# A change to a kernel

A Trainium2 kernel in Tile for eight cores. Each change is traced through the code before it is run; then its result is given, and at the end why.

## The inputs

From the reference program:

~~~python
D_MODEL = 1024
BATCH = 1
SEQ = 1024
DEPTH = 1
HEAD_DIM = 64
SB_HEADS = 8
DIFF_HEADS = 4
SB_WIDTH = SB_HEADS * HEAD_DIM
DIFF_QK_WIDTH = DIFF_HEADS * 2 * HEAD_DIM
DIFF_V_WIDTH = DIFF_HEADS * 2 * HEAD_DIM
N_BRANCHES = 2
IN_WIDTH = 3 * SB_WIDTH + 2 * DIFF_QK_WIDTH + DIFF_V_WIDTH + N_BRANCHES * D_MODEL
D_FF = 4 * D_MODEL
BLOCK_Q = 128
ROPE_THETA = 10000.0
LN_EPS = 1e-5
RMS_EPS = 1e-5
DEEPNORM_ALPHA = (2.0 * DEPTH) ** 0.25
DEEPNORM_BETA = (8.0 * DEPTH) ** -0.25
kernel_name = "hybrid_stickbreak_diffattn_gated_deepnorm"
_drawn_inputs = setup_float32
def setup_float32(seed: int = 0) -> dict:
    key = jax.random.key(0)
    ks = jax.random.split(key, 17)
    f32 = jnp.float32
    def dense(k, shape, fan_in, gain=1.0):
        return jax.random.normal(k, shape, f32) * (fan_in ** -0.5) * gain
    x = jax.random.normal(ks[0], (BATCH, SEQ, D_MODEL), f32)
    w_in = dense(ks[1], (DEPTH, D_MODEL, IN_WIDTH), D_MODEL)
    col_gain = np.ones((IN_WIDTH,), np.float32)
    col_gain[2 * SB_WIDTH:3 * SB_WIDTH] = DEEPNORM_BETA
    v_b_start = 3 * SB_WIDTH + 2 * DIFF_QK_WIDTH
    col_gain[v_b_start:v_b_start + DIFF_V_WIDTH] = DEEPNORM_BETA
    w_in = w_in * jnp.asarray(col_gain)
    w_branch_a = dense(ks[2], (DEPTH, SB_WIDTH, D_MODEL), SB_WIDTH, DEEPNORM_BETA)
    w_branch_b = dense(ks[3], (DEPTH, DIFF_V_WIDTH, D_MODEL), DIFF_V_WIDTH, DEEPNORM_BETA)
    w_out = dense(ks[4], (DEPTH, D_MODEL, D_MODEL), D_MODEL, DEEPNORM_BETA)
    lambda_q1 = 0.1 * jax.random.normal(ks[5], (DEPTH, HEAD_DIM), f32)
    lambda_k1 = 0.1 * jax.random.normal(ks[6], (DEPTH, HEAD_DIM), f32)
    lambda_q2 = 0.1 * jax.random.normal(ks[7], (DEPTH, HEAD_DIM), f32)
    lambda_k2 = 0.1 * jax.random.normal(ks[8], (DEPTH, HEAD_DIM), f32)
    subln_gain = 1.0 + 0.02 * jax.random.normal(ks[9], (DEPTH, 2 * HEAD_DIM), f32)
    ln1_gain = 1.0 + 0.02 * jax.random.normal(ks[10], (DEPTH, D_MODEL), f32)
    ln1_bias = 0.02 * jax.random.normal(ks[11], (DEPTH, D_MODEL), f32)
    w_ff1 = dense(ks[12], (DEPTH, D_MODEL, D_FF), D_MODEL, DEEPNORM_BETA)
    w_ff2 = dense(ks[13], (DEPTH, D_FF, D_MODEL), D_FF, DEEPNORM_BETA)
    ln2_gain = 1.0 + 0.02 * jax.random.normal(ks[14], (DEPTH, D_MODEL), f32)
    ln2_bias = 0.02 * jax.random.normal(ks[15], (DEPTH, D_MODEL), f32)
    return {"x": x, "w_in": w_in, "w_branch_a": w_branch_a, "w_branch_b": w_branch_b, "w_out": w_out,
            "lambda_q1": lambda_q1, "lambda_k1": lambda_k1, "lambda_q2": lambda_q2, "lambda_k2": lambda_k2,
            "subln_gain": subln_gain, "ln1_gain": ln1_gain, "ln1_bias": ln1_bias,
            "w_ff1": w_ff1, "w_ff2": w_ff2, "ln2_gain": ln2_gain, "ln2_bias": ln2_bias}
def setup_float32(seed=0):
    import zlib
    import numpy as np
    out = dict(_drawn_inputs(seed))
    spreads = {}
    factors = {'lambda_q1': 200.0,
     'lambda_k1': 5.066,
     'lambda_q2': 7.383,
     'lambda_k2': 8.0,
     'subln_gain': 27.045,
     'ln1_gain': 8.082,
     'ln1_bias': 7.798,
     'ln2_gain': 23.935,
     'ln2_bias': 23.699,
     'w_branch_a': 2.901}
    for name, (base, spread) in spreads.items():
        noise = np.random.default_rng([zlib.crc32(name.encode()), seed]).standard_normal(out[name].shape)
        drawn = base * np.exp(spread * noise) if base else spread * noise
        out[name] = __import__('jax').numpy.asarray(drawn.astype(out[name].dtype))
    for name, factor in factors.items():
        out[name] = (out[name] * factor).astype(out[name].dtype)
    return out
def setup_inputs():
    return {k: jnp.asarray(v).astype(jnp.bfloat16) for k, v in setup_float32(0).items()}
~~~

## The kernel

This version passes the check below.

~~~python
import math
import numpy as np
import ml_dtypes
from concourse import bass, mybir
from concourse.libnrt import CoreAddress, get_dma_mask_from_physical
from concourse.replica_groups import logical_to_physical_core_id
_ALL = ("core_a", "core_b", "hbm")
BF = mybir.dt.bfloat16
F32 = mybir.dt.float32
ACT = mybir.ActivationFunctionType
ALU = mybir.AluOpType
AX = mybir.AxisListType
ALPHA = 2.0 ** 0.25
EPS = 1e-5
LAM_INIT = 0.8 - 0.6 * math.exp(0.0)
NEG = -1.0e30
def input_shard_spec():
    return {}
def _route(arm, rank):
    phys = logical_to_physical_core_id(arm.logical - arm.logical % 8 + rank, arm.node_id_4)
    to = CoreAddress.from_physical(phys)
    return to.pnc, to.rid, get_dma_mask_from_physical(arm.pa.phys, phys)
def _arrivals(arm):
    me = arm.pa.phys
    total = 0
    for rank in range(8):
        if rank != arm.logical % 8:
            src = logical_to_physical_core_id(arm.logical - arm.logical % 8 + rank, arm.node_id_4)
            total += bin(get_dma_mask_from_physical(src, me)).count("1")
    return total
def _consts():
    i = np.arange(128)
    ident = np.eye(128)
    k, q = i[:, None], i[None, :]
    m_strict = np.where(k < q, 0.0, NEG)
    m_incl = np.where(k <= q, 0.0, NEG)
    ntri = np.where(k >= q, -1.0, 0.0)
    nstr = np.where(k < q, -1.0, 0.0)
    perm = np.zeros((128, 128))
    for h in (0, 64):
        for m in range(32):
            perm[h + m + 32, h + m] = -1.0
            perm[h + m, h + m + 32] = 1.0
    a_hi = float(ml_dtypes.bfloat16(ALPHA))
    mats = np.stack([ident, m_strict, m_incl, ntri, nstr, perm, a_hi * ident, (ALPHA - a_hi) * ident], axis=1)
    inv = 10000.0 ** (-np.arange(0, 64, 2, dtype=np.float32) / np.float32(64))
    ang = np.arange(1024, dtype=np.float32)[None, :] * inv.astype(np.float32)[:, None]
    cos, sin = np.cos(ang), np.sin(ang)
    cs = np.stack([np.concatenate([cos, cos, cos, cos]), np.concatenate([sin, sin, sin, sin])], axis=1)
    cs[:64] *= 0.125
    return mats.astype(ml_dtypes.bfloat16), cs.astype(ml_dtypes.bfloat16)
class Tri:
    def __init__(self, tile):
        self.tile = tile
    def __getitem__(self, key):
        _, b, q = key
        at = 1024 * b - 64 * b * (b - 1) - 128 * b
        return self.tile[:, at + q.start:at + q.stop]
def kernel(tc, ins, outs):
    nc = tc.nc
    out = outs[0]
    groups = [list(range(8))]
    mats_np, cs_np = _consts()
    mats_d = nc.inline_tensor(mats_np, name="own_mats")
    cs_d = nc.inline_tensor(cs_np, name="own_cossin")
    x_d = ins["x"][0]
    win_d = ins["w_in"][0]
    pid_s = nc.sync.partition_id()
    pid_a = nc.scalar.partition_id()
    sync_dep = mybir.DependencyInfo(mybir.DependencyClass.Sync, mybir.DependencyReason.DATA)
    def kp(ap):
        return ap.rearrange("(t p) c -> p t c", p=128)
    bulk = []
    def load(out, in_):
        d = nc.sync.dma_start(out=out, in_=in_)
        if len(bulk) >= 3:
            tc.add_manual_dep(d.ins, bulk[-3].ins.name, sync_dep, reason="pace")
        bulk.append(d)
    with (
        tc.sbuf_pool(name="pers", bufs=1) as pers,
        tc.sbuf_pool(name="share", bufs=1) as share,
        tc.sbuf_pool(name="late", bufs=1) as late,
        tc.psum_pool(name="ps", bufs=1) as ps,
        tc.manual_schedule(engines={mybir.EngineType.PE, mybir.EngineType.Activation, mybir.EngineType.DVE}),
    ):
        mats = pers.tile([128, 8, 128], BF, name="mats")
        ident = mats[:, 0, :]
        xrow = pers.tile([128, 1024], BF, name="xrow")
        wbra = share.tile([128, 4, 1024], BF, name="wbra", offset=0)
        wbrb = share.tile([128, 4, 1024], BF, name="wbrb", offset=8192)
        wout = share.tile([128, 8, 1024], BF, name="wout", offset=16384)
        wff1 = pers.tile([128, 8, 4096], BF, name="wff1")
        wff2a = pers.tile([128, 4, 1024], BF, name="wff2a")
        lnp = pers.tile([128, 4, 1024], BF, name="lnp")
        lncol = pers.tile([128, 2, 8], BF, name="lncol")
        lncol_f = pers.tile([128, 2, 8], F32, name="lncol_f")
        sublg = pers.tile([128, 1], BF, name="sublg")
        sublg_f = pers.tile([128, 1], F32, name="sublg_f")
        lam4 = pers.tile([128, 4, 64], BF, name="lam4")
        lamt = pers.tile([128, 8], F32, name="lamt")
        lamp = pers.tile([128, 2, 64], F32, name="lamp")
        mhalf = pers.tile([128, 4], F32, name="mhalf")
        nc.gpsimd.memset(mhalf[:], -0.5)
        g_send = [pers.tile([128, 8, 128], BF, name=f"g_send{g}") for g in range(2)]
        g_recv = [pers.tile([128, 8, 128], BF, name=f"g_recv{g}") for g in range(2)]
        ya_send = pers.tile([128, 8, 64], BF, name="ya_send")
        ya_recv = pers.tile([128, 8, 64], BF, name="ya_recv")
        yd_send = pers.tile([128, 8, 128], BF, name="yd_send")
        yd_recv = pers.tile([128, 8, 128], BF, name="yd_recv")
        xT = late.tile([128, 8, 1024], BF, name="xT", offset=0)
        wG = late.tile([128, 8, 256], BF, name="wG", offset=16384)
        coll_cm = tc.collective(replica_groups=groups, shared_outs=[g_recv[0][:], g_recv[1][:], yd_recv[:], ya_recv[:]], sems=4)
        coll = coll_cm.__enter__()
        def a2a(n, dst, src):
            inc = coll.remote_dma_broadcast_einops(dst[:], src[:], remote_sem=coll.sems[n], rearrange="R p S f -> S p R f")
            coll.wait_inc(coll.sems[n], inc, acquire=[dst[:]])
        def mm(shape=(128, 512), dtype=F32):
            return ps.tile(list(shape), dtype, name="mm", tag="mm", bufs=6)
        with tc.sbuf_pool(name="ph1", bufs=1) as p1:
            wA = p1.tile([128, 8, 256], BF, name="wA")
            wV = p1.tile([128, 8, 192], BF, name="wV")
            sq2 = p1.tile([128, 1024], BF, name="sq2")
            skA = p1.tile([128, 1024], BF, name="skA")
            kz = p1.tile([128, 1024], BF, name="kz")
            dq = p1.tile([128, 1024], BF, name="dq")
            dk = p1.tile([128, 1024], BF, name="dk")
            vv = p1.tile([128, 8, 193], BF, name="vv")
            cs = p1.tile([128, 2, 1024], BF, name="cs")
            draw = p1.tile([128, 1024], BF, name="draw")
            dt1 = p1.tile([128, 512], BF, name="dt1")
            dt2 = p1.tile([128, 512], BF, name="dt2")
            m2 = p1.tile([128, 2, 8], F32, name="m2")
            negmb = p1.tile([128, 8], BF, name="negmb")
            rl = p1.tile([128, 8], F32, name="rl")
            st = p1.tile([128, 16], F32, name="st")
            px_cm = tc.sbuf_pool(name="px", bufs=1)
            px = px_cm.__enter__()
            x_sb = px.tile([128, 8, 1024], BF, name="x_sb")
            nc.vector.memset(kz[64:128, :], 0.0)
            nc.gpsimd.memset(dq[64:128, :], 0.0)
            nc.gpsimd.memset(dk[64:128, :], 0.0)
            nc.gpsimd.memset(dk[64:65, :], 1.0)
            nc.vector.memset(vv[:, :, 192:193], 1.0)
            def wcol(pid, base, w):
                return kp(win_d[:, bass.ds(pid * w + base, w)])
            def xload(i):
                nc.sync.dma_start(out=x_sb[:, i, :], in_=x_d[i * 128:(i + 1) * 128, :])
            nc.scalar.dma_start(out=mats[:, 0:1, :], in_=mats_d[:, 0:1, :])
            nc.scalar.activation(out=rl[:, 0:1], in_=mhalf[:, 0:1], func=ACT.Softplus)
            for i in range(4):
                xload(i)
            nc.sync.dma_start(out=wA[:, :, 0:64], in_=wcol(pid_s, 0, 64))
            nc.sync.dma_start(out=wA[:, :, 64:128], in_=wcol(pid_s, 512, 64))
            xload(4)
            nc.sync.dma_start(out=wA[:, :, 128:192], in_=wcol(pid_s, 1536, 64))
            nc.sync.dma_start(out=wA[:, :, 192:256], in_=wcol(pid_s, 2048, 64))
            for i in range(5, 8):
                xload(i)
            nc.sync.dma_start(out=mats[:, 1:8, :], in_=mats_d[:, 1:8, :])
            nc.sync.dma_start(out=cs[:], in_=cs_d[:])
            nc.sync.dma_start(out=wV[:, :, 0:64], in_=wcol(pid_s, 1024, 64))
            nc.sync.dma_start(out=wV[:, :, 64:192], in_=kp(win_d[:, bass.ds((pid_s // 2) * 128 + 2560, 128)]))
            nc.sync.dma_start(out=wG[:], in_=wcol(pid_s, 3072, 256))
            for n, nm in enumerate(("lambda_q1", "lambda_k1", "lambda_q2", "lambda_k2")):
                nc.sync.dma_start(out=lam4[:, n, :], in_=ins[nm][0:1, :].broadcast_to([128, 64]))
            nc.sync.dma_start(out=sublg[:], in_=ins["subln_gain"].rearrange("o d -> d o"))
            nc.sync.dma_start(out=lncol[:, 0, :], in_=ins["ln1_gain"][0].rearrange("(t p) -> p t", p=128))
            nc.sync.dma_start(out=lncol[:, 1, :], in_=ins["ln1_bias"][0].rearrange("(t p) -> p t", p=128))
            nc.sync.dma_start(out=xrow[:], in_=x_d[bass.ds(pid_s * 128, 128), :])
            wb, wa, wo, w1, w2 = (kp(ins[nm][0]) for nm in ("w_branch_b", "w_branch_a", "w_out", "w_ff1", "w_ff2"))
            for dst, src in ((wbrb, wb), (wbra, wa)):
                for c in range(2):
                    load(dst[:, 2 * c:2 * c + 2, :], src[:, 2 * c:2 * c + 2, :])
            for c in range(4):
                load(wout[:, 2 * c:2 * c + 2, :], wo[:, 2 * c:2 * c + 2, :])
            for c in range(16):
                load(wff1[:, :, c * 256:(c + 1) * 256], w1[:, :, c * 256:(c + 1) * 256])
            for n, nm in enumerate(("ln1_gain", "ln1_bias", "ln2_gain", "ln2_bias")):
                load(lnp[:, n, :], ins[nm][0:1, :].broadcast_to([128, 1024]))
            for c in range(2):
                load(wff2a[:, 2 * c:2 * c + 2, :], w2[:, 2 * c:2 * c + 2, :])
            def xpose(i):
                tp = mm((128, 8, 128), BF)
                for t in range(8):
                    nc.tensor.transpose(tp[:, t, :], x_sb[:, i, t * 128:(t + 1) * 128], ident)
                if i not in (5, 7):
                    nc.vector.tensor_copy(out=xT[:, :, i * 128:(i + 1) * 128], in_=tp[:])
                else:
                    nc.scalar.copy(out=xT[:, :, i * 128:(i + 1) * 128], in_=tp[:])
            def proj_s(h):
                hs = slice(h * 512, (h + 1) * 512)
                pa = mm()
                for t in range(8):
                    nc.tensor.matmul(pa[:], wA[:, t, 0:128], xT[:, t, hs], start=t == 0, stop=t == 7)
                nc.scalar.activation(out=sq2[0:64, hs], in_=pa[0:64, :], func=ACT.Copy, scale=0.125)
                nc.vector.tensor_copy(out=kz[0:64, hs], in_=pa[64:128, :])
                nc.vector.tensor_copy(out=skA[0:64, hs], in_=pa[64:128, :])
                nc.scalar.activation(out=sq2[64:128, hs], in_=pa[0:64, :], func=ACT.Copy, scale=0.125)
                if h == 0:
                    nc.vector.tensor_scalar(out=skA[64:128, 0:384], in0=pa[64:128, 128:512], scalar1=-1.0, scalar2=None, op0=ALU.mult)
                else:
                    nc.vector.tensor_scalar(out=skA[64:128, 384:896], in0=pa[64:128, :], scalar1=-1.0, scalar2=None, op0=ALU.mult)
            def proj_d(h):
                hs = slice(h * 512, (h + 1) * 512)
                pd = mm()
                for t in range(8):
                    nc.tensor.matmul(pd[:], wA[:, t, 128:256], xT[:, t, hs], start=t == 0, stop=t == 7)
                nc.scalar.copy(out=draw[:, hs], in_=pd[:])
            def rope(h):
                hs = slice(h * 512, (h + 1) * 512)
                pr = mm()
                nc.tensor.matmul(pr[:], mats[:, 5, :], draw[:, hs], start=True, stop=True)
                nc.vector.tensor_tensor(out=dt1[:], in0=draw[:, hs], in1=cs[:, 0, hs], op=ALU.mult)
                nc.vector.tensor_tensor(out=dt2[:], in0=pr[:], in1=cs[:, 1, hs], op=ALU.mult)
                nc.vector.tensor_tensor(out=dq[0:64, hs], in0=dt1[0:64, :], in1=dt2[0:64, :], op=ALU.add)
                nc.vector.tensor_tensor(out=dk[0:64, hs], in0=dt1[64:128, :], in1=dt2[64:128, :], op=ALU.add)
            def cols(b, h):
                return max(128 * b, 512 * h), 512 * (h + 1)
            def pass_a(b, h):
                lo, hi = cols(b, h)
                n = hi - lo
                diag = lo == 128 * b
                z = mm()
                nc.tensor.matmul(z[:, 0:n], kz[:, 128 * b:128 * b + 128], sq2[:, lo:hi], start=True, stop=not diag)
                if diag:
                    nc.tensor.matmul(z[:, 0:128], ident, mats[:, 1, :], start=False, stop=True)
                nc.scalar.activation(out=sp[:, b, lo:hi], in_=z[:, 0:n], func=ACT.Softplus)
            def pass_1(i, c):
                n = min(512, 128 * (i + 1) - 512 * c)
                last = 512 * c + n == 128 * (i + 1)
                zz = mm()
                nc.tensor.matmul(zz[:, 0:n], dq[:, i * 128:(i + 1) * 128], dk[:, 512 * c:512 * c + n], start=True, stop=not last)
                if last:
                    nc.tensor.matmul(zz[:, n - 128:n], mats[:, 2, :], ident, start=False, stop=True)
                nc.vector.tensor_reduce(out=m2[:, c, i:i + 1], in_=zz[:, 0:n], axis=AX.X, op=ALU.max, negate=True)
            def rowmax_a(h):
                fs = slice(4 * h, 4 * h + 4)
                if h == 0:
                    nc.vector.tensor_copy(out=negmb[:, fs], in_=m2[:, 0, fs])
                else:
                    nc.vector.tensor_tensor(out=negmb[:, fs], in0=m2[:, 0, fs], in1=m2[:, 1, fs], op=ALU.min)
            def rowmax_b(h):
                mr = mm()
                for i in range(4):
                    nc.tensor.matmul(mr[64:65, i * 128:(i + 1) * 128], negmb[:, 4 * h + i:4 * h + i + 1], ident, start=True, stop=True, tile_position=(0, 64))
                nc.vector.tensor_copy(out=dq[64:65, h * 512:(h + 1) * 512], in_=mr[64:65, :])
            def values(i):
                pv = mm()
                for t in range(8):
                    nc.tensor.matmul(pv[:, 0:192], xT[:, t, i * 128:(i + 1) * 128], wV[:, t, :], start=t == 0, stop=t == 7)
                nc.vector.tensor_copy(out=vv[:, i, 0:192], in_=pv[:, 0:192])
            P = [ps.tile([128, 512], F32, name=f"P{h}", tag=f"acc{h}", bufs=1) for h in range(2)]
            def chain(b, h):
                lo, hi = cols(b, h)
                base = 512 * h
                diag = lo == 128 * b
                first = diag and hi - lo == 128
                if not first:
                    plo, _ = cols(b + 1, h)
                    nc.tensor.matmul(P[h][:, plo - base:512], mats[:, 4, :], sp[:, b + 1, plo:hi], start=False, stop=False, skip_group_check=True)
                    nc.tensor.matmul(P[h][:, plo - base:512], skA[:, 128 * b:128 * b + 128], sq2[:, plo:hi], start=False, stop=True, skip_group_check=True)
                if diag:
                    nc.tensor.matmul(P[h][:, lo - base:lo - base + 128], kz[:, 128 * b:128 * b + 128], sq2[:, lo:lo + 128], start=first, stop=False, skip_group_check=True)
                nc.tensor.matmul(P[h][:, lo - base:512], mats[:, 3, :], sp[:, b, lo:hi], start=False, stop=True, skip_group_check=True)
                nc.scalar.activation(out=aT[:, b, lo:hi], in_=P[h][:, lo - base:512], func=ACT.Exp)
                if diag:
                    nc.gpsimd.affine_select(out=aT[:, b, lo:lo + 128], in_=aT[:, b, lo:lo + 128], pattern=[[1, 128]], compare_op=ALU.is_gt, fill=0.0, base=0, channel_multiplier=-1)
            def pass_2(b, h):
                lo, hi = cols(b, h)
                n = hi - lo
                diag = lo == 128 * b
                z = mm()
                nc.tensor.matmul(z[:, 0:n], dk[:, 128 * b:128 * b + 128], dq[:, lo:hi], start=True, stop=not diag)
                if diag:
                    nc.tensor.matmul(z[:, 0:128], ident, mats[:, 2, :], start=False, stop=True)
                nc.scalar.activation(out=pT[:, b, lo:hi], in_=z[:, 0:n], func=ACT.Exp)
            def av_d(i):
                po = mm()
                for b in range(i + 1):
                    nc.tensor.matmul(po[:, 0:129], pT[:, b, i * 128:(i + 1) * 128], vv[:, b, 64:193], start=b == 0, stop=b == i)
                nc.vector.reciprocal(out=rl[:, i:i + 1], in_=po[:, 128:129])
                nc.vector.tensor_scalar(out=yd_send[:, i, :], in0=po[:, 0:128], scalar1=rl[:, i:i + 1], scalar2=None, op0=ALU.mult)
            def av_s(h):
                po = mm((128, 4, 64))
                for j in range(4):
                    i = 4 * h + j
                    for b in range(i + 1):
                        nc.tensor.matmul(po[:, j, :], aT[:, b, i * 128:(i + 1) * 128], vv[:, b, 0:64], start=b == 0, stop=b == i)
                nc.scalar.copy(out=ya_send[:, 4 * h:4 * h + 4, :], in_=po[:])
            def gate_pieces(g, h, k):
                hs = slice(h * 512, (h + 1) * 512)
                held = {}
                def piece(t0):
                    if t0 == 0:
                        held["p"] = mm()
                    pg = held["p"]
                    for t in range(t0, t0 + k):
                        nc.tensor.matmul(pg[:], wG[:, t, g * 128:(g + 1) * 128], xT[:, t, hs], start=t == 0, stop=t == 7)
                    if t0 + k == 8:
                        gt = p1.tile([128, 512], F32, name="gt", tag="draw")
                        nc.scalar.activation(out=gt[:], in_=pg[:], func=ACT.Tanh, scale=0.5)
                        nc.vector.tensor_scalar(out=g_send[g][:, 4 * h:4 * h + 4, :], in0=gt[:].rearrange("p (s f) -> p s f", s=4), scalar1=0.5, scalar2=0.5, op0=ALU.mult, op1=ALU.add)
                return [lambda t0=t0: piece(t0) for t0 in range(0, 8, k)]
            for i in range(4):
                xpose(i)
            proj_s(0)
            xpose(4)
            proj_d(0)
            for i in range(5, 8):
                xpose(i)
            rope(0)
            proj_s(1)
            px_cm.__exit__(None, None, None)
            p1b_cm = tc.sbuf_pool(name="p1b", bufs=1, reuse_waits="tile")
            p1b = p1b_cm.__enter__()
            sp, aT, pT = (Tri(p1b.tile([128, 4608], BF, name=nm)) for nm in ("sp", "aT", "pT"))
            for b in (3, 2, 1, 0):
                pass_a(b, 0)
            proj_d(1)
            nc.vector.tensor_tensor(out=lamp[:], in0=lam4[:, 0:4:2, :], in1=lam4[:, 1:4:2, :], op=ALU.mult)
            nc.vector.tensor_reduce(out=lamt[:, 0:2], in_=lamp[:], axis=AX.X, op=ALU.add)
            nc.vector.tensor_copy(out=sublg_f[:], in_=sublg[:])
            nc.vector.tensor_copy(out=lncol_f[:], in_=lncol[:])
            pass_a(7, 1)
            pass_a(6, 1)
            pass_a(5, 1)
            pass_1(0, 0)
            pass_a(4, 1)
            rope(1)
            pass_1(1, 0)
            pass_a(3, 1)
            values(0)
            pass_1(2, 0)
            pass_a(2, 1)
            pass_1(3, 0)
            rowmax_a(0)
            pass_a(1, 1)
            values(1)
            pass_a(0, 1)
            pass_1(4, 0)
            pass_1(4, 1)
            values(2)
            rowmax_b(0)
            chain(7, 1)
            pass_1(5, 0)
            values(3)
            chain(6, 1)
            chain(3, 0)
            values(4)
            pass_1(5, 1)
            chain(5, 1)
            chain(2, 0)
            pass_2(0, 0)
            pass_1(6, 0)
            pass_1(6, 1)
            chain(4, 1)
            values(5)
            pass_2(1, 0)
            pass_1(7, 0)
            chain(1, 0)
            pass_1(7, 1)
            chain(3, 1)
            rowmax_a(1)
            values(6)
            pass_2(2, 0)
            chain(0, 0)
            chain(2, 1)
            pass_2(3, 0)
            values(7)
            rowmax_b(1)
            chain(1, 1)
            gp = gate_pieces(0, 0, 2) + gate_pieces(0, 1, 2)
            nc.scalar.activation(out=lamt[:, 2:4], in_=lamt[:, 0:2], func=ACT.Exp)
            av_s(0)
            pass_2(0, 1)
            pass_2(1, 1)
            gp[0]()
            chain(0, 1)
            nc.vector.tensor_tensor(out=lamt[:, 4:5], in0=lamt[:, 2:3], in1=lamt[:, 3:4], op=ALU.subtract)
            nc.vector.tensor_scalar(out=lamt[:, 5:6], in0=lamt[:, 4:5], scalar1=LAM_INIT, scalar2=-1.0, op0=ALU.add, op1=ALU.mult)
            nlam = lamt[:, 5:6]
            pass_2(2, 1)
            gp[1]()
            pass_2(3, 1)
            av_d(0)
            av_d(1)
            pass_2(4, 1)
            gp[2]()
            av_s(1)
            a2a(3, ya_recv, ya_send)
            pass_2(5, 1)
            pass_2(6, 1)
            pass_2(7, 1)
            av_d(2)
            av_d(3)
            gp[3]()
            for i in range(4, 8):
                av_d(i)
            a2a(2, yd_recv, yd_send)
            for f in gp[4:]:
                f()
            a2a(0, g_recv[0], g_send[0])
            yy = p1.tile([128, 2, 4, 128], F32, name="yy", tag="cs")
            y, ysq = yy[:, 0], yy[:, 1]
            yn = p1.tile([128, 4, 128], BF, name="yn", tag="dt1")
            ybT = p1.tile([128, 4, 128], BF, name="ybT", tag="dt2")
            yaT = p1.tile([128, 8, 128], BF, name="yaT", tag="sq2")
            nc.vector.scalar_tensor_tensor(out=y, in0=yd_recv[:, 1:8:2, :], scalar=nlam, in1=yd_recv[:, 0:8:2, :], op0=ALU.mult, op1=ALU.add)
            nc.vector.tensor_tensor(out=ysq, in0=y, in1=y, op=ALU.mult)
            nc.vector.tensor_reduce(out=st[:, 0:4], in_=ysq, axis=AX.X, op=ALU.add)
            nc.vector.tensor_scalar(out=st[:, 4:8], in0=st[:, 0:4], scalar1=1.0 / 128, scalar2=EPS, op0=ALU.mult, op1=ALU.add)
            nc.gpsimd.tensor_tensor(out=st[:, 8:12], in0=st[:, 4:8], in1=mhalf[:], op=ALU.pow)
            gate_pieces(1, 0, 8)[0]()
            tpa = mm((128, 8, 128), BF)
            yar = ya_recv[:].rearrange("p r f -> p (r f)")
            for hh in range(4):
                nc.tensor.transpose(tpa[:, hh, :], yar[:, hh * 128:(hh + 1) * 128], ident)
            nc.scalar.copy(out=yaT[:, 0:4, :], in_=tpa[:, 0:4, :])
            for hh in range(4):
                nc.vector.tensor_scalar(out=yn[:, hh, :], in0=y[:, hh, :], scalar1=st[:, 8 + hh:9 + hh], scalar2=None, op0=ALU.mult)
            gate_pieces(1, 1, 8)[0]()
            a2a(1, g_recv[1], g_send[1])
            p1b_cm.__exit__(None, None, None)
            def yb_turn():
                tpb = mm((128, 8, 128), BF)
                for hh in range(4):
                    nc.tensor.transpose(tpb[:, hh, :], yn[:, hh, :], ident)
                nc.vector.tensor_scalar(out=ybT[:], in0=tpb[:, 0:4, :], scalar1=sublg_f[:, 0:1], scalar2=1.0 - LAM_INIT, op0=ALU.mult, op1=ALU.mult)
            mT = late.tile([128, 8, 128], BF, name="mT", offset=16384)
            pAB = {}
            for nm, w, yT in (("A", wbra, yaT), ("B", wbrb, ybT)):
                for dd in range(2):
                    if (nm, dd) == ("A", 1):
                        yb_turn()
                    pp = mm((128, 4, 128))
                    pAB[nm, dd] = pp
                    for j in range(4):
                        dcol = slice((2 * j + dd) * 128, (2 * j + dd + 1) * 128)
                        for e in range(4):
                            nc.tensor.matmul(pp[:, j, :], w[:, e, dcol], yT[:, e, :], start=e == 0, stop=e == 3)
            pm = []
            for n in range(2):
                pm.append(ps.tile([128, 512], F32, name=f"pm{n}", tag=f"acc{n}", bufs=1))
                for a in (6, 7):
                    nc.tensor.matmul(pm[n][:], mats[:, a, :], xrow[:, n * 512:(n + 1) * 512], start=a == 6, stop=False)
            tA = [late.tile([128, 4, 128], BF, name=f"tA{dd}", offset=12288 + 2048 * dd) for dd in range(2)]
            tB = [late.tile([128, 4, 128], BF, name=f"tB{dd}", offset=13312 + 2048 * dd) for dd in range(2)]
            for dd in range(2):
                nc.vector.tensor_tensor(out=tA[dd][:], in0=pAB["A", dd][:], in1=g_recv[dd][:, 0:4, :], op=ALU.mult)
            for dd in range(2):
                nc.vector.tensor_tensor(out=tB[dd][:], in0=pAB["B", dd][:], in1=g_recv[dd][:, 4:8, :], op=ALU.mult)
                nc.vector.tensor_tensor(out=mT[:, 4 * dd:4 * dd + 4, :], in0=tA[dd][:], in1=tB[dd][:], op=ALU.add)
        coll_cm.__exit__(None, None, None)
        with tc.sbuf_pool(name="ph2", bufs=1, reuse_waits="tile") as p2:
            wff2b = p2.tile([128, 20, 1024], BF, name="wff2b")
            for c in (0, 1, 2, 3, 8, 9, 4, 5, 6, 7):
                load(wff2b[:, 2 * c:2 * c + 2, :], w2[:, 4 + 2 * c:6 + 2 * c, :])
            def norm_stats(bs):
                mv = p2.tile([128, 4], F32, name="mv", tag="mv", bufs=2)
                nc.vector.bn_aggr(out=mv[:, 0:2], in_=bs[:].rearrange("p a b -> p (a b)"))
                nc.vector.tensor_scalar(out=mv[:, 3:4], in0=mv[:, 1:2], scalar1=EPS, scalar2=None, op0=ALU.add)
                nc.gpsimd.tensor_tensor(out=mv[:, 2:3], in0=mv[:, 3:4], in1=mhalf[:, 0:1], op=ALU.pow)
                nc.vector.scalar_tensor_tensor(out=mv[:, 3:4], in0=mv[:, 0:1], scalar=-1.0, in1=mv[:, 2:3], op0=ALU.mult, op1=ALU.mult)
                return mv
            def normed(pp, xhat, mv):
                nc.vector.tensor_scalar(out=xhat[:, 0:512], in0=pp[0][:], scalar1=mv[:, 0:1], scalar2=mv[:, 2:3], op0=ALU.subtract, op1=ALU.mult)
                nc.scalar.activation(out=xhat[:, 512:1024], in_=pp[1][:], func=ACT.Identity, bias=mv[:, 3:4], scale=mv[:, 2:3])
            bs1 = p2.tile([128, 2, 6], F32, name="bs1")
            for dd in range(2):
                for n in range(2):
                    for j in range(4):
                        nc.tensor.matmul(pm[n][:], mT[:, 4 * dd + j, :], wout[:, 2 * j + dd, n * 512:(n + 1) * 512], start=False, stop=dd == 1 and j == 3)
            for n in range(2):
                nc.vector.bn_stats(out=bs1[:, n, :], in_=pm[n][:])
            mv1 = norm_stats(bs1)
            xhat = late.tile([128, 1024], BF, name="xhat", offset=18432)
            normed(pm, xhat, mv1)
            x1T = late.tile([128, 8, 128], BF, name="x1T", offset=8192)
            for q in range(4):
                tpx = mm((128, 8, 128), BF)
                for t in (2 * q, 2 * q + 1):
                    nc.tensor.transpose(tpx[:, t, :], xhat[:, t * 128:(t + 1) * 128], ident)
                for t in (2 * q, 2 * q + 1):
                    if t in (0, 1, 4, 5, 6):
                        nc.vector.tensor_scalar(out=x1T[:, t, :], in0=tpx[:, t, :], scalar1=lncol_f[:, 0, t:t + 1], scalar2=lncol_f[:, 1, t:t + 1], op0=ALU.mult, op1=ALU.add)
                    else:
                        nc.scalar.activation(out=x1T[:, t, :], in_=tpx[:, t, :], func=ACT.Identity, scale=lncol_f[:, 0, t:t + 1], bias=lncol_f[:, 1, t:t + 1])
            xa2 = late.tile([128, 1024], BF, name="xa2", offset=10240)
            wff2c = share.tile([128, 8, 1024], BF, name="wff2c", offset=16384)
            for c in range(4):
                load(wff2c[:, 2 * c:2 * c + 2, :], w2[:, 24 + 2 * c:26 + 2 * c, :])
            hT = late.tile([128, 32, 128], BF, name="hT", offset=0)
            for c in range(8):
                ph = mm((128, 4, 128))
                for j in range(4):
                    f = 4 * c + j
                    for t in range(8):
                        nc.tensor.matmul(ph[:, j, :], wff1[:, t, f * 128:(f + 1) * 128], x1T[:, t, :], start=t == 0, stop=t == 7)
                hr = p2.tile([128, 4, 128], BF, name="hr", tag="hr", bufs=2)
                nc.scalar.activation(out=hr[:], in_=ph[:], func=ACT.Relu)
                nc.vector.tensor_tensor(out=hT[:, 4 * c:4 * c + 4, :], in0=hr[:], in1=ph[:], op=ALU.mult)
                if c in (1, 2):
                    nc.scalar.activation(out=lnp[:, c - 1, :], in_=lnp[:, c - 1, :], func=ACT.Copy, scale=ALPHA)
                if c == 4:
                    nc.vector.tensor_tensor(out=xa2[:], in0=xhat[:], in1=lnp[:, 0, :], op=ALU.mult)
                if c == 5:
                    nc.vector.tensor_tensor(out=xa2[:], in0=xa2[:], in1=lnp[:, 1, :], op=ALU.add)
            bs2 = p2.tile([128, 2, 6], F32, name="bs2")
            pf = []
            for n in range(2):
                ns = slice(n * 512, (n + 1) * 512)
                pf.append(ps.tile([128, 512], F32, name=f"pf{n}", tag=f"acc{n}", bufs=1))
                for f in range(32):
                    w = wff2a[:, f, ns] if f < 4 else wff2b[:, f - 4, ns] if f < 24 else wff2c[:, f - 24, ns]
                    nc.tensor.matmul(pf[n][:], hT[:, f, :], w, start=f == 0, stop=f == 31)
                    if f == 16:
                        nc.tensor.matmul(pf[n][:], ident, xa2[:, ns], start=False, stop=False)
                nc.vector.bn_stats(out=bs2[:, n, :], in_=pf[n][:])
            mv2 = p2.tile([128, 4], F32, name="mv2")
            t0 = p2.tile([128, 512], F32, name="t0")
            xh2 = p2.tile([128, 512], BF, name="xh2")
            o_mine = [p2.tile([128, 512], BF, name=f"o_mine{n}") for n in range(2)]
            nc.vector.bn_aggr(out=mv2[:, 0:2], in_=bs2[:].rearrange("p a b -> p (a b)"))
            nc.vector.tensor_scalar(out=mv2[:, 3:4], in0=mv2[:, 1:2], scalar1=EPS, scalar2=None, op0=ALU.add)
            nc.gpsimd.tensor_tensor(out=mv2[:, 2:3], in0=mv2[:, 3:4], in1=mhalf[:, 0:1], op=ALU.pow)
            nc.vector.scalar_tensor_tensor(out=t0[:], in0=pf[0][:], scalar=mv2[:, 0:1], in1=lnp[:, 2, 0:512], op0=ALU.subtract, op1=ALU.mult)
            nc.vector.scalar_tensor_tensor(out=mv2[:, 3:4], in0=mv2[:, 0:1], scalar=-1.0, in1=mv2[:, 2:3], op0=ALU.mult, op1=ALU.mult)
            nc.scalar.activation(out=xh2[:], in_=pf[1][:], func=ACT.Identity, bias=mv2[:, 3:4], scale=mv2[:, 2:3])
            nc.vector.scalar_tensor_tensor(out=o_mine[0][:], in0=t0[:], scalar=mv2[:, 2:3], in1=lnp[:, 3, 0:512], op0=ALU.mult, op1=ALU.add)
            nc.vector.tensor_tensor(out=xh2[:], in0=xh2[:], in1=lnp[:, 2, 512:1024], op=ALU.mult)
            nc.vector.tensor_tensor(out=o_mine[1][:], in0=xh2[:], in1=lnp[:, 3, 512:1024], op=ALU.add)
            o_all = [share.tile([128, 8, 512], BF, name=f"o_all{n}", offset=8192 * n) for n in range(2)]
            with tc.collective(replica_groups=groups, shared_outs=[o_all[0][:], o_all[1][:]], sems=2) as cc:
                for arm in tc.SwitchCoreId([mybir.EngineType.Pool]):
                    rank = arm.logical % 8
                    if rank:
                        pnc, rid, mask = _route(arm, 0)
                        for n in range(2):
                            cc.remote_dma(o_all[n][:, rank, :], o_mine[n][:], remote_sem=cc.sems[n], pid=pnc, routing_id=rid, dma_engine_mask=mask)
                    else:
                        cc.wait_entry_barrier(synchronizes=[o_all[0][:], o_all[1][:]])
                        for n in range(2):
                            cc.wait_inc(cc.sems[n], _arrivals(arm), acquire=[o_all[n][:]])
            with tc.If(pid_s == 0):
                for n in range(2):
                    ns = slice(n * 512, (n + 1) * 512)
                    nc.sync.dma_start(out=out[0, 0:128, ns], in_=o_mine[n][:])
                    nc.sync.dma_start(out=out[0, 128:1024, ns].rearrange("(r p) f -> p r f", p=128), in_=o_all[n][:, 1:8, :])
~~~

## The check

Each version is built for the chip and then run in the instruction-level simulator with its race detector on. The run must end, and the outputs must be finite and agree with the reference within bounds. A version can fail by a data race, a semaphore race, a deadlock, NaN or inf, wrong values, a read of memory that it has not written, or a refusal by the build. The simulator fills memory that was never written with NaN and refuses most reads of bytes that still belong to an earlier tile. Tile gives a tile its slot at its first write; tiles of one tag take their slots in the order in which the code first writes them, while other ready work may be reordered; a deadlock over slots is found when the kernel is built.

## Change 1, to the kernel above

~~~diff
--- before.py
+++ after.py
@@ -71,11 +71,19 @@
     def kp(ap):
         return ap.rearrange("(t p) c -> p t c", p=128)
     bulk = []
-    def load(out, in_):
+    later = []
+    def load(out, in_, after=None):
         d = nc.sync.dma_start(out=out, in_=in_)
+        if after is not None:
+            tc.add_manual_dep(d.ins, after.ins.name, sync_dep, reason="exchange first")
         if len(bulk) >= 3:
             tc.add_manual_dep(d.ins, bulk[-3].ins.name, sync_dep, reason="pace")
         bulk.append(d)
+    def issue(n, after=None):
+        for dst, src in later[:n]:
+            load(dst, src, after)
+            after = None
+        del later[:n]
     with (
         tc.sbuf_pool(name="pers", bufs=1) as pers,
         tc.sbuf_pool(name="share", bufs=1) as share,
@@ -114,6 +122,7 @@
         def a2a(n, dst, src):
             inc = coll.remote_dma_broadcast_einops(dst[:], src[:], remote_sem=coll.sems[n], rearrange="R p S f -> S p R f")
             coll.wait_inc(coll.sems[n], inc, acquire=[dst[:]])
+            return coll.last_trigger
         def mm(shape=(128, 512), dtype=F32):
             return ps.tile(list(shape), dtype, name="mm", tag="mm", bufs=6)
         with tc.sbuf_pool(name="ph1", bufs=1) as p1:
@@ -136,6 +145,10 @@
             px_cm = tc.sbuf_pool(name="px", bufs=1)
             px = px_cm.__enter__()
             x_sb = px.tile([128, 8, 1024], BF, name="x_sb")
+            nc.vector.memset(dt1[:], 0.0)
+            warm = mm()
+            for _ in range(6):
+                nc.tensor.matmul(warm[:], dt1[:, 0:128], dt1[:], start=True, stop=True)
             nc.vector.memset(kz[64:128, :], 0.0)
             nc.gpsimd.memset(dq[64:128, :], 0.0)
             nc.gpsimd.memset(dk[64:128, :], 0.0)
@@ -170,23 +183,28 @@
             wb, wa, wo, w1, w2 = (kp(ins[nm][0]) for nm in ("w_branch_b", "w_branch_a", "w_out", "w_ff1", "w_ff2"))
             for dst, src in ((wbrb, wb), (wbra, wa)):
                 for c in range(2):
-                    load(dst[:, 2 * c:2 * c + 2, :], src[:, 2 * c:2 * c + 2, :])
+                    later.append((dst[:, 2 * c:2 * c + 2, :], src[:, 2 * c:2 * c + 2, :]))
             for c in range(4):
-                load(wout[:, 2 * c:2 * c + 2, :], wo[:, 2 * c:2 * c + 2, :])
+                later.append((wout[:, 2 * c:2 * c + 2, :], wo[:, 2 * c:2 * c + 2, :]))
             for c in range(16):
-                load(wff1[:, :, c * 256:(c + 1) * 256], w1[:, :, c * 256:(c + 1) * 256])
+                later.append((wff1[:, :, c * 256:(c + 1) * 256], w1[:, :, c * 256:(c + 1) * 256]))
             for n, nm in enumerate(("ln1_gain", "ln1_bias", "ln2_gain", "ln2_bias")):
-                load(lnp[:, n, :], ins[nm][0:1, :].broadcast_to([128, 1024]))
+                later.append((lnp[:, n, :], ins[nm][0:1, :].broadcast_to([128, 1024])))
             for c in range(2):
-                load(wff2a[:, 2 * c:2 * c + 2, :], w2[:, 2 * c:2 * c + 2, :])
+                later.append((wff2a[:, 2 * c:2 * c + 2, :], w2[:, 2 * c:2 * c + 2, :]))
+            issue(17)
             def xpose(i):
                 tp = mm((128, 8, 128), BF)
                 for t in range(8):
                     nc.tensor.transpose(tp[:, t, :], x_sb[:, i, t * 128:(t + 1) * 128], ident)
-                if i not in (5, 7):
-                    nc.vector.tensor_copy(out=xT[:, :, i * 128:(i + 1) * 128], in_=tp[:])
+                cols = slice(i * 128, (i + 1) * 128)
+                if i == 4:
+                    nc.scalar.copy(out=xT[:, :, cols], in_=tp[:])
+                elif i == 7:
+                    nc.scalar.copy(out=xT[:, 0:4, cols], in_=tp[:, 0:4, :])
+                    nc.vector.tensor_copy(out=xT[:, 4:8, cols], in_=tp[:, 4:8, :])
                 else:
-                    nc.scalar.copy(out=xT[:, :, i * 128:(i + 1) * 128], in_=tp[:])
+                    nc.vector.tensor_copy(out=xT[:, :, cols], in_=tp[:])
             def proj_s(h):
                 hs = slice(h * 512, (h + 1) * 512)
                 pa = mm()
@@ -194,12 +212,11 @@
                     nc.tensor.matmul(pa[:], wA[:, t, 0:128], xT[:, t, hs], start=t == 0, stop=t == 7)
                 nc.scalar.activation(out=sq2[0:64, hs], in_=pa[0:64, :], func=ACT.Copy, scale=0.125)
                 nc.vector.tensor_copy(out=kz[0:64, hs], in_=pa[64:128, :])
-                nc.vector.tensor_copy(out=skA[0:64, hs], in_=pa[64:128, :])
-                nc.scalar.activation(out=sq2[64:128, hs], in_=pa[0:64, :], func=ACT.Copy, scale=0.125)
-                if h == 0:
-                    nc.vector.tensor_scalar(out=skA[64:128, 0:384], in0=pa[64:128, 128:512], scalar1=-1.0, scalar2=None, op0=ALU.mult)
-                else:
-                    nc.vector.tensor_scalar(out=skA[64:128, 384:896], in0=pa[64:128, :], scalar1=-1.0, scalar2=None, op0=ALU.mult)
+                nc.vector.tensor_copy(out=sq2[64:128, hs], in_=sq2[0:64, hs])
+            def key_steps(h):
+                lo, hi = max(128, 512 * h), 512 * (h + 1)
+                nc.vector.tensor_copy(out=skA[0:64, hi - 512:hi], in_=kz[0:64, hi - 512:hi])
+                nc.vector.tensor_scalar(out=skA[64:128, lo - 128:hi - 128], in0=kz[0:64, lo:hi], scalar1=-1.0, scalar2=None, op0=ALU.mult)
             def proj_d(h):
                 hs = slice(h * 512, (h + 1) * 512)
                 pd = mm()
@@ -210,7 +227,7 @@
                 hs = slice(h * 512, (h + 1) * 512)
                 pr = mm()
                 nc.tensor.matmul(pr[:], mats[:, 5, :], draw[:, hs], start=True, stop=True)
-                nc.vector.tensor_tensor(out=dt1[:], in0=draw[:, hs], in1=cs[:, 0, hs], op=ALU.mult)
+                (nc.gpsimd if h == 0 else nc.vector).tensor_tensor(out=dt1[:], in0=draw[:, hs], in1=cs[:, 0, hs], op=ALU.mult)
                 nc.vector.tensor_tensor(out=dt2[:], in0=pr[:], in1=cs[:, 1, hs], op=ALU.mult)
                 nc.vector.tensor_tensor(out=dq[0:64, hs], in0=dt1[0:64, :], in1=dt2[0:64, :], op=ALU.add)
                 nc.vector.tensor_tensor(out=dk[0:64, hs], in0=dt1[64:128, :], in1=dt2[64:128, :], op=ALU.add)
@@ -308,19 +325,16 @@
             proj_d(0)
             for i in range(5, 8):
                 xpose(i)
-            rope(0)
-            proj_s(1)
             px_cm.__exit__(None, None, None)
             p1b_cm = tc.sbuf_pool(name="p1b", bufs=1, reuse_waits="tile")
             p1b = p1b_cm.__enter__()
             sp, aT, pT = (Tri(p1b.tile([128, 4608], BF, name=nm)) for nm in ("sp", "aT", "pT"))
             for b in (3, 2, 1, 0):
                 pass_a(b, 0)
+            rope(0)
+            proj_s(1)
             proj_d(1)
-            nc.vector.tensor_tensor(out=lamp[:], in0=lam4[:, 0:4:2, :], in1=lam4[:, 1:4:2, :], op=ALU.mult)
-            nc.vector.tensor_reduce(out=lamt[:, 0:2], in_=lamp[:], axis=AX.X, op=ALU.add)
-            nc.vector.tensor_copy(out=sublg_f[:], in_=sublg[:])
-            nc.vector.tensor_copy(out=lncol_f[:], in_=lncol[:])
+            key_steps(0)
             pass_a(7, 1)
             pass_a(6, 1)
             pass_a(5, 1)
@@ -329,6 +343,7 @@
             rope(1)
             pass_1(1, 0)
             pass_a(3, 1)
+            key_steps(1)
             values(0)
             pass_1(2, 0)
             pass_a(2, 1)
@@ -361,6 +376,10 @@
             pass_1(7, 1)
             chain(3, 1)
             rowmax_a(1)
+            nc.vector.tensor_tensor(out=lamp[:], in0=lam4[:, 0:4:2, :], in1=lam4[:, 1:4:2, :], op=ALU.mult)
+            nc.vector.tensor_reduce(out=lamt[:, 0:2], in_=lamp[:], axis=AX.X, op=ALU.add)
+            nc.vector.tensor_copy(out=sublg_f[:], in_=sublg[:])
+            nc.vector.tensor_copy(out=lncol_f[:], in_=lncol[:])
             values(6)
             pass_2(2, 0)
             chain(0, 0)
@@ -396,7 +415,7 @@
             gp[3]()
             for i in range(4, 8):
                 av_d(i)
-            a2a(2, yd_recv, yd_send)
+            issue(4, a2a(2, yd_recv, yd_send))
             for f in gp[4:]:
                 f()
             a2a(0, g_recv[0], g_send[0])
@@ -419,7 +438,7 @@
             for hh in range(4):
                 nc.vector.tensor_scalar(out=yn[:, hh, :], in0=y[:, hh, :], scalar1=st[:, 8 + hh:9 + hh], scalar2=None, op0=ALU.mult)
             gate_pieces(1, 1, 8)[0]()
-            a2a(1, g_recv[1], g_send[1])
+            issue(len(later), a2a(1, g_recv[1], g_send[1]))
             p1b_cm.__exit__(None, None, None)
             def yb_turn():
                 tpb = mm((128, 8, 128), BF)
@@ -458,20 +477,22 @@
             def norm_stats(bs):
                 mv = p2.tile([128, 4], F32, name="mv", tag="mv", bufs=2)
                 nc.vector.bn_aggr(out=mv[:, 0:2], in_=bs[:].rearrange("p a b -> p (a b)"))
-                nc.vector.tensor_scalar(out=mv[:, 3:4], in0=mv[:, 1:2], scalar1=EPS, scalar2=None, op0=ALU.add)
-                nc.gpsimd.tensor_tensor(out=mv[:, 2:3], in0=mv[:, 3:4], in1=mhalf[:, 0:1], op=ALU.pow)
+                nc.gpsimd.scalar_tensor_tensor(out=mv[:, 2:3], in0=mv[:, 1:2], scalar=EPS, in1=mhalf[:, 0:1], op0=ALU.add, op1=ALU.pow)
                 nc.vector.scalar_tensor_tensor(out=mv[:, 3:4], in0=mv[:, 0:1], scalar=-1.0, in1=mv[:, 2:3], op0=ALU.mult, op1=ALU.mult)
                 return mv
             def normed(pp, xhat, mv):
                 nc.vector.tensor_scalar(out=xhat[:, 0:512], in0=pp[0][:], scalar1=mv[:, 0:1], scalar2=mv[:, 2:3], op0=ALU.subtract, op1=ALU.mult)
                 nc.scalar.activation(out=xhat[:, 512:1024], in_=pp[1][:], func=ACT.Identity, bias=mv[:, 3:4], scale=mv[:, 2:3])
-            bs1 = p2.tile([128, 2, 6], F32, name="bs1")
+            bs1 = p2.tile([128, 4, 6], F32, name="bs1")
+            def quarter_stats(bs, pp, n):
+                for h in range(2):
+                    nc.vector.bn_stats(out=bs[:, 2 * n + h, :], in_=pp[n][:, 256 * h:256 * h + 256])
             for dd in range(2):
-                for n in range(2):
+                for n, lo, hi in ((0, 0, 512), (1, 0, 512)) if dd == 0 else ((0, 0, 512), (1, 0, 256), (1, 256, 512)):
                     for j in range(4):
-                        nc.tensor.matmul(pm[n][:], mT[:, 4 * dd + j, :], wout[:, 2 * j + dd, n * 512:(n + 1) * 512], start=False, stop=dd == 1 and j == 3)
+                        nc.tensor.matmul(pm[n][:, lo:hi], mT[:, 4 * dd + j, :], wout[:, 2 * j + dd, n * 512 + lo:n * 512 + hi], start=False, stop=dd == 1 and j == 3)
             for n in range(2):
-                nc.vector.bn_stats(out=bs1[:, n, :], in_=pm[n][:])
+                quarter_stats(bs1, pm, n)
             mv1 = norm_stats(bs1)
             xhat = late.tile([128, 1024], BF, name="xhat", offset=18432)
             normed(pm, xhat, mv1)
@@ -505,24 +526,23 @@
                     nc.vector.tensor_tensor(out=xa2[:], in0=xhat[:], in1=lnp[:, 0, :], op=ALU.mult)
                 if c == 5:
                     nc.vector.tensor_tensor(out=xa2[:], in0=xa2[:], in1=lnp[:, 1, :], op=ALU.add)
-            bs2 = p2.tile([128, 2, 6], F32, name="bs2")
-            pf = []
-            for n in range(2):
-                ns = slice(n * 512, (n + 1) * 512)
-                pf.append(ps.tile([128, 512], F32, name=f"pf{n}", tag=f"acc{n}", bufs=1))
-                for f in range(32):
+            bs2 = p2.tile([128, 4, 6], F32, name="bs2")
+            pf = [ps.tile([128, 512], F32, name=f"pf{n}", tag=f"acc{n}", bufs=1) for n in range(2)]
+            for n, f0, f1, lo, hi in ((0, 0, 24, 0, 512), (1, 0, 24, 0, 512), (0, 24, 32, 0, 512), (1, 24, 32, 0, 256), (1, 24, 32, 256, 512)):
+                ns = slice(n * 512 + lo, n * 512 + hi)
+                for f in range(f0, f1):
                     w = wff2a[:, f, ns] if f < 4 else wff2b[:, f - 4, ns] if f < 24 else wff2c[:, f - 24, ns]
-                    nc.tensor.matmul(pf[n][:], hT[:, f, :], w, start=f == 0, stop=f == 31)
+                    nc.tensor.matmul(pf[n][:, lo:hi], hT[:, f, :], w, start=f == 0, stop=f == 31)
                     if f == 16:
                         nc.tensor.matmul(pf[n][:], ident, xa2[:, ns], start=False, stop=False)
-                nc.vector.bn_stats(out=bs2[:, n, :], in_=pf[n][:])
+            for n in range(2):
+                quarter_stats(bs2, pf, n)
             mv2 = p2.tile([128, 4], F32, name="mv2")
             t0 = p2.tile([128, 512], F32, name="t0")
             xh2 = p2.tile([128, 512], BF, name="xh2")
             o_mine = [p2.tile([128, 512], BF, name=f"o_mine{n}") for n in range(2)]
             nc.vector.bn_aggr(out=mv2[:, 0:2], in_=bs2[:].rearrange("p a b -> p (a b)"))
-            nc.vector.tensor_scalar(out=mv2[:, 3:4], in0=mv2[:, 1:2], scalar1=EPS, scalar2=None, op0=ALU.add)
-            nc.gpsimd.tensor_tensor(out=mv2[:, 2:3], in0=mv2[:, 3:4], in1=mhalf[:, 0:1], op=ALU.pow)
+            nc.gpsimd.scalar_tensor_tensor(out=mv2[:, 2:3], in0=mv2[:, 1:2], scalar=EPS, in1=mhalf[:, 0:1], op0=ALU.add, op1=ALU.pow)
             nc.vector.scalar_tensor_tensor(out=t0[:], in0=pf[0][:], scalar=mv2[:, 0:1], in1=lnp[:, 2, 0:512], op0=ALU.subtract, op1=ALU.mult)
             nc.vector.scalar_tensor_tensor(out=mv2[:, 3:4], in0=mv2[:, 0:1], scalar=-1.0, in1=mv2[:, 2:3], op0=ALU.mult, op1=ALU.mult)
             nc.scalar.activation(out=xh2[:], in_=pf[1][:], func=ACT.Identity, bias=mv2[:, 3:4], scale=mv2[:, 2:3])
@@ -543,6 +563,7 @@
                             cc.wait_inc(cc.sems[n], _arrivals(arm), acquire=[o_all[n][:]])
             with tc.If(pid_s == 0):
                 for n in range(2):
+                    nc.sync.dma_start(out=out[0, 0:128, n * 512:(n + 1) * 512], in_=o_mine[n][:])
+                for n in range(2):
                     ns = slice(n * 512, (n + 1) * 512)
-                    nc.sync.dma_start(out=out[0, 0:128, ns], in_=o_mine[n][:])
                     nc.sync.dma_start(out=out[0, 128:1024, ns].rearrange("(r p) f -> p r f", p=128), in_=o_all[n][:, 1:8, :])
~~~

### Trace

1. Hunks in order.
- `load` gains `after`; `later` and `issue(n, after)` are new. They touch only the SP queue.
- `a2a` returns `coll.last_trigger`.
- `dt1` is zeroed and read by six matmuls into a new `mm` tile, `warm`.
- Thirty weight loads go into `later`; `issue(17)` sends the first ones.
- `xpose` changes who evacuates `tp`, and names a local `cols`.
- `proj_s` drops the `skA` writes and fills `sq2[64:128]` from `sq2[0:64]`; `key_steps` writes `skA` from `kz`.
- `rope(0)` computes `dt1` on GpSimd.
- `rope(0)` and `proj_s(1)` move after the four `pass_a(b, 0)`.
- The lambda, `sublg_f` and `lncol_f` work moves after `rowmax_a(1)`.
- `issue(4, ...)` and `issue(len(later), ...)` follow two exchanges.
- The norm statistics use `[128, 4, 6]`, and the add and pow become one GpSimd instruction.
- The `wout` and second feed-forward matmuls are reordered and split into halves of bank `acc1`.
- The output DMAs are reordered.

2. Are all weights still loaded? `later` holds 2+2+4+16+4+2 = 30. `issue(17)` takes 8 branch and `wout` loads and `wff1` chunks 0 to 8. `issue(4)` takes chunks 9 to 12. Nine remain: chunks 13 to 15, four `lnp`, two `wff2a`. `del later[:n]` shortens the list each time, and `len(later)` is 9 when its argument is evaluated. `lnp` is first read at `c == 1`, and `wff1` in the `c` loop; both reads stand after the issue in code, so Tile records each read after its write.

3. Could the held loads hang? Only the first load of each group takes `after`, but the pace edge reaches back to `bulk[-3]`. A load waits for an exchange's trigger, whose inputs are `yd_send` or `g_send[1]`. Those need `wA`, `wV`, `wG`, `mats`, `cs`, all sent before any bulk load in code (the identity in `mats` on ScalarE's queue, the rest on SP). No producer of the exchange waits for a held load, so no cycle forms. What `coll.last_trigger` holds, and whether it has `.ins`, is not printed.

4. The warm tile: `dt1` is written in full by `nc.vector.memset(dt1[:], 0.0)` before the matmuls read `dt1[:, 0:128]` and `dt1[:]`, so no NaN. Shape 128x512 fp32 is 2048 bytes, one bank. It has no reader; its release depends on its accessors, which are six PE matmuls early in PE order. The seventh `mm` tile can take the slot.

5. `xpose(7)`: ScalarE reads `tp[:, 0:4, :]` and VectorE `tp[:, 4:8, :]`. The tile is 8·128·2 = 2048 bytes, one bank. The Trainium skill's PSUM page says two engines reading one bank and quadrant at once collide, even at disjoint columns. Tile serializes any two engines' accesses to one bank within a tensor, which orders this pair. The local `cols` shadows the later function only inside `xpose`. All of `xT` is still written.

6. `skA` coverage by hand. h=0: lo=128, hi=512, so `skA[0:64, 0:512]` and `skA[64:128, 0:384]` from `kz[0:64, 128:512]`. h=1: lo=512, hi=1024, so `skA[0:64, 512:1024]` and `skA[64:128, 384:896]`. These are the old ranges; the sign and the bf16 rounding match. Columns 896 to 1023 of the lower half stay unwritten. Does `chain(7, 1)` read them? There lo=896, hi-lo=128, so `first` is true and the `skA` matmul is skipped. `chain(6, 1)` reads 768 to 895, which are written. Both `key_steps` precede the first chain on DVE.

7. `sq2[64:128, hs]` copies the already scaled bf16 values, equal to the former second activation. `pass_a(b, 0)` reads `sq2[:, 128b:512]` and `kz[:, 128b:...]` for b up to 3, all from `proj_s(0)` and the earlier memset of `kz[64:128, :]`. `pass_a(7, 1)` comes after `proj_s(1)`.

8. The earlier `px` exit: `x_sb` is last read by `xpose(7)`, before the exit in code. `sp` may reuse those bytes, and `reuse_waits="tile"` makes its writers wait for those reads. The moved `rope(0)` and `proj_s(1)` never touch `x_sb`.

9. `rope(0)` on GpSimd has `draw`, `cs` and `dt1`, all SBUF; the PSUM operand `pr` stays on VectorE. `dt1` crosses engines: warm matmuls read it, GpSimd writes it, VectorE reads and later rewrites it. Tile tracks each pair. `dt1[64:128, :]` with `dt2[64:128, :]` keeps equal start quadrants.

10. PSUM slot order: each moved function evacuates its `mm` tile right after filling it. ACT order is draw(0), half of xpose 7, four Softplus, `sq2` of h=1, draw(1). DVE order is xpose copies, `rope(0)`, `proj_s(1)`. Neither waits on something later in its own queue.

11. The moved lambda work: `lamt[:, 0:2]` is written after `rowmax_a(1)` and read by the Exp after `chain(1, 1)`. `sublg_f` is first read in `yb_turn`, `lncol_f` at `x1T`. Writers stay ahead.

12. Statistics: four `bn_stats` of 256 columns fill `[128, 4, 6]`, every group equal in count, and `bn_aggr` takes 24 values. The variance plus EPS raised to -0.5 is the same formula; `mv[:, 3:4]` is written before its read. All operands of `nc.gpsimd.scalar_tensor_tensor` are SBUF fp32. GpSimd already ran `pow`; whether it takes this two-operation form the Trainium skill does not say.

13. `pf` accumulation. pf[0] takes f=0..23 plus `xa2` at f=16, then 24..31. pf[1] takes 0..23 at full width, then 24..31 on columns 0:256, then on 256:512. `start` is true only at f=0 with lo=0, hi=512, so each bank's bits are cleared once and set over 512 columns; every later write adds. Each half sums 32 products and `xa2` once. The weight slice `ns` is offset by lo, so columns agree. `pm` works the same way: the identity seed with a=6 starts it, and dd=1 splits bank 1.

14. Does the first half's `stop` break the second half? `stop` maps to `last_mm`, which by the skill's PSUM page has no effect on the chip. A check of groups exists, since `chain` passes `skip_group_check=True`; here the second half continues `start=False` after a stop on 0:256. Columns 256:512 were opened and not stopped themselves. Whether the check counts by bank or by column is not printed; this stays a residual risk.

15. Do the statistics read too early? Both `quarter_stats` calls follow the last matmul in code and read the same tensors, so they wait for the writes. `pf` reuses `acc0` and `acc1` after `normed` reads `pm`, in code order.

16. Output: both `o_mine` stores, then both `o_all` stores, to disjoint rows; each source is written before. Order between them does not matter.

17. Weighing: no race, unwritten read or cycle was found, and the arithmetic is preserved. The riskiest new access is the split accumulation in `acc1`, carried by `start=f == 0` over the full bank; the residual doubts are checks on that group and on the GpSimd instruction. The forecast is a pass.

Verdict before the run: it passes the check (chance of passing: 80 in 100).

### Result

The version was refused by the build.

~~~text
ValueError: I-987: Engine Pool is invalid for TensorScalarPtr instruction. Must be DVE. A scalar_tensor_tensor runs only on the Vector engine (DVE), and the compiler refuses the program. Use nc.vector.scalar_tensor_tensor
~~~

## Trying a fix

The message says that `scalar_tensor_tensor` is a TensorScalarPtr instruction, refused on engine Pool and accepted only on DVE. Step 12 left that form open. The change folded the EPS add and the `ALU.pow` into `nc.gpsimd.scalar_tensor_tensor` at two places: in `norm_stats`, writing `mv[:, 2:3]`, and in the final normalisation, writing `mv2[:, 2:3]`. The message names no line, and both have the refused form. A repair has to supply variance plus EPS and its power -0.5 in instructions that their engines take. The starting version passed with `nc.vector.tensor_scalar` for the add and `nc.gpsimd.tensor_tensor` for the power. Moving the fused form to VectorE would rest on a power that no printed line runs there, so only these two lines are split again. The rest of the change stays.

~~~diff
--- before.py
+++ after.py
@@ -478,5 +478,6 @@
                 mv = p2.tile([128, 4], F32, name="mv", tag="mv", bufs=2)
                 nc.vector.bn_aggr(out=mv[:, 0:2], in_=bs[:].rearrange("p a b -> p (a b)"))
-                nc.gpsimd.scalar_tensor_tensor(out=mv[:, 2:3], in0=mv[:, 1:2], scalar=EPS, in1=mhalf[:, 0:1], op0=ALU.add, op1=ALU.pow)
+                nc.vector.tensor_scalar(out=mv[:, 3:4], in0=mv[:, 1:2], scalar1=EPS, scalar2=None, op0=ALU.add)
+                nc.gpsimd.tensor_tensor(out=mv[:, 2:3], in0=mv[:, 3:4], in1=mhalf[:, 0:1], op=ALU.pow)
                 nc.vector.scalar_tensor_tensor(out=mv[:, 3:4], in0=mv[:, 0:1], scalar=-1.0, in1=mv[:, 2:3], op0=ALU.mult, op1=ALU.mult)
                 return mv
@@ -543,5 +544,6 @@
             o_mine = [p2.tile([128, 512], BF, name=f"o_mine{n}") for n in range(2)]
             nc.vector.bn_aggr(out=mv2[:, 0:2], in_=bs2[:].rearrange("p a b -> p (a b)"))
-            nc.gpsimd.scalar_tensor_tensor(out=mv2[:, 2:3], in0=mv2[:, 1:2], scalar=EPS, in1=mhalf[:, 0:1], op0=ALU.add, op1=ALU.pow)
+            nc.vector.tensor_scalar(out=mv2[:, 3:4], in0=mv2[:, 1:2], scalar1=EPS, scalar2=None, op0=ALU.add)
+            nc.gpsimd.tensor_tensor(out=mv2[:, 2:3], in0=mv2[:, 3:4], in1=mhalf[:, 0:1], op=ALU.pow)
             nc.vector.scalar_tensor_tensor(out=t0[:], in0=pf[0][:], scalar=mv2[:, 0:1], in1=lnp[:, 2, 0:512], op0=ALU.subtract, op1=ALU.mult)
             nc.vector.scalar_tensor_tensor(out=mv2[:, 3:4], in0=mv2[:, 0:1], scalar=-1.0, in1=mv2[:, 2:3], op0=ALU.mult, op1=ALU.mult)
~~~

Both refused instructions are gone, and their replacements stood in the version that passed. Column 3 holds variance plus EPS until GpSimd has read it, and the later VectorE write waits for that read, so no race is added. The refusal may have hidden a second fault: the split group in `acc1` after its first `stop`, or the dependency on `coll.last_trigger`. Neither shows a fault in the printed code, so a pass is likelier. Chance of passing: 85 in 100.

The patched version stopped with an error in the simulator.

~~~text
concourse.bass_interp.WorkerFailure: Worker process crashed during simulation: 2 (exit code 1), 3 (exit code 1), 4 (exit code 1), 5 (exit code 1), 6 (exit code 1), 7 (exit code 1), 8 (exit code 1)
Worker 2 raised RuntimeError: I-977: start=False matmul into pm1_932 outside an open accumulation group in that PSUM bank (none started, already stopped, or the data belongs to another group): missing start=True?
(The other workers' errors are in this exception's `raised`, and on stderr.)
~~~

### A second try, on top of the first

The run shows that the first fault is gone: the build took the split power, and a fault it hid now shows, the doubt that step 14 left open. The message refuses a `start=False` matmul into `pm1` with no open group in its bank. `pm[1]` is opened by the a=6 matmul. With dd=1, columns 0:256 go first, and `stop=dd == 1 and j == 3` closes the group at their fourth matmul. Columns 256:512 then continue with `start=False`, likely the refused matmul. The added pass over halves with an unchanged stop set this off. `pf[1]` repeats it: `stop=f == 31` fires on 0:256 before 256:512 begins. A repair can stop each bank once, on its last matmul, where `hi == 512`. A new start would clear the bank's bits; the halves stay.

~~~diff
--- before.py
+++ after.py
@@ -492,5 +492,5 @@
                 for n, lo, hi in ((0, 0, 512), (1, 0, 512)) if dd == 0 else ((0, 0, 512), (1, 0, 256), (1, 256, 512)):
                     for j in range(4):
-                        nc.tensor.matmul(pm[n][:, lo:hi], mT[:, 4 * dd + j, :], wout[:, 2 * j + dd, n * 512 + lo:n * 512 + hi], start=False, stop=dd == 1 and j == 3)
+                        nc.tensor.matmul(pm[n][:, lo:hi], mT[:, 4 * dd + j, :], wout[:, 2 * j + dd, n * 512 + lo:n * 512 + hi], start=False, stop=dd == 1 and j == 3 and hi == 512)
             for n in range(2):
                 quarter_stats(bs1, pm, n)
@@ -534,5 +534,5 @@
                 for f in range(f0, f1):
                     w = wff2a[:, f, ns] if f < 4 else wff2b[:, f - 4, ns] if f < 24 else wff2c[:, f - 24, ns]
-                    nc.tensor.matmul(pf[n][:, lo:hi], hT[:, f, :], w, start=f == 0, stop=f == 31)
+                    nc.tensor.matmul(pf[n][:, lo:hi], hT[:, f, :], w, start=f == 0, stop=f == 31 and hi == 512)
                     if f == 16:
                         nc.tensor.matmul(pf[n][:], ident, xa2[:, ns], start=False, stop=False)
~~~

Each bank now has one start and one stop, the stop on its last matmul; `pm[0]` and `pf[0]` keep theirs, since their `hi` is 512. The sums do not change. The risk is a check that counts columns: 0:256 would then count as open when `quarter_stats` reads them, or a half may not match the full-width group. The message speaks of the bank, which favours a pass. Chance of passing: 77 in 100.

The patched version passed the check.

The runs bear out both causes: the build accepts the split power, and the group check accepts these groups with one stop each, on the last matmul. The first patch removes the refused instructions and adds no wait beyond those of the starting version's two-instruction power. The second moves only `stop` flags, which have no effect on the chip's sums, so it satisfies the simulator's check and changes nothing else. Neither was run on a chip. The first try was wrong that neither doubt shows a fault in the printed code: the early stops on columns 0:256 stand there, in both `pm[1]` and `pf[1]`. It gives up the fused add and power, with the intermediate in `mv[:, 3:4]` and `mv2[:, 3:4]`. The `pm` and `pf` edits were not tested apart. No other printed place needs mending.

## Why change 1 failed

Two rules decide the case, and both come from the messages. A `scalar_tensor_tensor` is built only for the Vector engine; before the change, an addition there and a `tensor_tensor` power on Pool kept these lines legal. Where the group check is not skipped, as `chain` skips it with `skip_group_check=True`, an accumulation group has to be open in the PSUM bank for a `start=False` matmul; before, the groups in `pm` and `pf` each had their `stop` on their last matmul. On a chip that `stop` changes nothing, as step 14 says: the second rule is the simulator's.

On a chip. The build refuses this version, so no program exists and nothing reaches a chip.

The trace in hindsight. Step 12 went wrong. It showed the operands to be SBUF fp32 and noted that `pow` already ran on GpSimd, then left the two-operation form open. Legality for the engine does not follow from `nc.gpsimd.tensor_tensor`, a different instruction. The printed kernel gave a hint only: its other `scalar_tensor_tensor` calls are all on `nc.vector`, and it splits the addition from the power across two engines at these two places, as it also does for `st`. The rule itself had to be known.

Step 14 found the second fault as a doubt: a half that goes on with `start=False` after a stop on 0:256. The run answers it: the check refuses that, and with the stop held back to the last half the split group passes. Step 13 is right that the sums are preserved; it says that `pm` works the same way but does not follow `stop` there.

Step 17 named both doubts as residual and still forecast a pass, so its verdict was wrong. Step 10's ACT order omits the `sq2` activation of h=0 and the copy of `xpose(4)`, which both precede draw(0), and its DVE order omits the copies of `proj_s(0)`; the conclusion stands.

To carry over. When a change fuses two instructions or moves one to another engine, check that the exact instruction is allowed on that engine, not only its ALU operation and operands: `scalar_tensor_tensor` runs only on the Vector engine, though `tensor_tensor` with `pow` is built on Pool. When a matmul group is split into column passes over one bank, recompute `stop` too, so that it falls on the group's last matmul in that bank, unless the group check is skipped. A bank may hold several groups in turn, as in `rowmax_b`, where each matmul has its own start and stop.
